# A change to a kernel

A Trainium2 kernel in Tile for eight cores. Each change is traced through the code before it is run; then its result is given, and at the end why.

## The inputs

From the reference program:

~~~python
D_MODEL = 1024
BATCH = 1
SEQ = 512
DEPTH = 1
MIX_WIDTH = D_MODEL
POOL_WIDTH = MIX_WIDTH // 2
SGU_WIDTH = MIX_WIDTH - POOL_WIDTH
POOL_WINDOWS = (2, 4, 8, 16)
N_POOL_GROUPS = len(POOL_WINDOWS)
POOL_GROUP_DIM = POOL_WIDTH // N_POOL_GROUPS
SGU_HEADS = 4
SGU_HEAD_DIM = SGU_WIDTH // SGU_HEADS
SGU_CHUNK = 128
IN_WIDTH = POOL_WIDTH + 2 * SGU_WIDTH
PEER_HEADS = 8
PEER_N_KEYS = 128
PEER_N_EXPERTS = PEER_N_KEYS * PEER_N_KEYS
PEER_D_QUERY = 256
PEER_D_HALF = PEER_D_QUERY // 2
PEER_TOPK = 16
PEER_TOKEN_BLOCK = 128
NORM_EPS = 1e-6
kernel_name = "hybrid_pool_sgu_peer_block"
_drawn_inputs = setup_float32
def setup_float32(seed: int = 0) -> dict:
    key = jax.random.key(0)
    ks = jax.random.split(key, 20)
    f32 = jnp.float32
    L = DEPTH
    def nrm(k, shape, scale):
        return jax.random.normal(k, shape, f32) * scale
    def gain(k, shape):
        return 1.0 + 0.02 * jax.random.normal(k, shape, f32)
    return {
        "x": jax.random.normal(ks[0], (BATCH, SEQ, D_MODEL), f32),
        "norm_mix": gain(ks[1], (L, D_MODEL)),
        "w_in": nrm(ks[2], (L, D_MODEL, IN_WIDTH), D_MODEL ** -0.5),
        "pool_w": nrm(ks[3], (L, N_POOL_GROUPS, POOL_GROUP_DIM, POOL_GROUP_DIM), POOL_GROUP_DIM ** -0.5),
        "pool_scale": gain(ks[4], (L, N_POOL_GROUPS, POOL_GROUP_DIM)),
        "sgu_ln_g": gain(ks[5], (L, SGU_HEADS, SGU_HEAD_DIM)),
        "sgu_ln_b": nrm(ks[6], (L, SGU_HEADS, SGU_HEAD_DIM), 0.02),
        "sgu_w": nrm(ks[7], (L, SGU_HEADS, SGU_CHUNK, SGU_CHUNK), SGU_CHUNK ** -0.5),
        "sgu_b": gain(ks[8], (L, SGU_HEADS, SGU_CHUNK)),
        "out_norm_pool": gain(ks[9], (L, POOL_WIDTH)),
        "out_norm_sgu": gain(ks[10], (L, SGU_WIDTH)),
        "w_out": nrm(ks[11], (L, MIX_WIDTH, D_MODEL), MIX_WIDTH ** -0.5),
        "norm_ffn": gain(ks[12], (L, D_MODEL)),
        "peer_wq": nrm(ks[13], (L, D_MODEL, PEER_HEADS * PEER_D_QUERY), D_MODEL ** -0.5),
        "peer_keys": nrm(ks[14], (L, 2, PEER_N_KEYS, PEER_D_HALF), PEER_D_HALF ** -0.5),
        "peer_u": nrm(ks[15], (L, PEER_N_EXPERTS, D_MODEL), D_MODEL ** -0.5),
        "peer_v": nrm(ks[16], (L, PEER_N_EXPERTS, D_MODEL), PEER_TOPK ** -0.5),
        "norm_final": gain(ks[17], (D_MODEL,)),
    }
def setup_float32(seed=0):
    import zlib
    import numpy as np
    out = dict(_drawn_inputs(seed))
    spreads = {}
    factors = {'norm_mix': 2.708,
     'pool_scale': 13.423,
     'sgu_ln_g': 32.23,
     'sgu_ln_b': 31.297,
     'sgu_b': 24.341,
     'out_norm_pool': 13.339,
     'out_norm_sgu': 12.338,
     'norm_ffn': 14.993,
     'norm_final': 8.3}
    for name, (base, spread) in spreads.items():
        noise = np.random.default_rng([zlib.crc32(name.encode()), seed]).standard_normal(out[name].shape)
        drawn = base * np.exp(spread * noise) if base else spread * noise
        out[name] = __import__('jax').numpy.asarray(drawn.astype(out[name].dtype))
    for name, factor in factors.items():
        out[name] = (out[name] * factor).astype(out[name].dtype)
    return out
def setup_inputs():
    return {k: jnp.asarray(v).astype(jnp.bfloat16) for k, v in setup_float32(0).items()}
~~~

## The kernel

This version passes the check below. Lines that stand in the diff are not repeated here, as marked.

~~~python
import contextlib
import numpy as np
import ml_dtypes
import concourse.bass as bass
from concourse import mybir
F = mybir.ActivationFunctionType
A = mybir.AluOpType
BF = mybir.dt.bfloat16
F32 = mybir.dt.float32
I32 = mybir.dt.int32
GROUPS = [list(range(8))]
EPS = 1e-6
CH = ("core_a", "core_b", "hbm")
WINS = (2, 4, 8, 16)
def input_shard_spec():
    return {
        "peer_u": (None, CH, None),
        "peer_v": (None, CH, None),
        "peer_wq": (None, None, CH),
    }
def _tables():
    tab = np.zeros((8, 128, 320), np.float32)
    for c in range(8):
        for g, w in enumerate(WINS):
            for t in range(64):
                cnt = min(c * 64 + t + 1, w)
                for back in range(cnt):
                    s = t - back
# ... lines 29 to 43 stand in the diff
    out = outs[0]
    x = ins["x"][0]
    tab_d = nc.inline_tensor(_tables(), name="tab")
    st_d = nc.inline_tensor(_statics(), name="stat")
    x1_d = nc.dram_tensor("x1_d", [64, 1024], F32)
    def after(dma, inst):
        tc.add_manual_dep(dma.ins, inst.ins.name, mybir.DependencyInfo(mybir.DependencyClass.Sync, mybir.DependencyReason.DATA), reason="load order")
    with contextlib.ExitStack() as es:
        cp = es.enter_context(tc.sbuf_pool(name="cp", bufs=1))
        wk = es.enter_context(tc.sbuf_pool(name="wk", bufs=2))
# ... lines 54 to 72 stand in the diff
                src = src.rearrange("(k p) -> k p", p=128)
# ... lines 74 to 82 stand in the diff
        nc.sync.dma_start(out=tab[:], in_=tab_d[bass.ds(pid * 128, 128), :])
# ... lines 84 to 91 stand in the diff
        nc.sync.dma_start(out=w_u[:], in_=wi[:, :, 512:1024])
        wpool = cp.tile([128, 4, 128], BF, name="wpool")
        nc.sync.dma_start(out=wpool[:], in_=ins["pool_w"][0].rearrange("g c d -> c g d"))
        wo = ins["w_out"][0].rearrange("(k p) n -> p k n", p=128)
        w_o = []
        for n in range(2):
            t = big.tile([128, 8, 512], BF, name=f"w_o{n}", tag="b8")
# ... lines 99 to 105 stand in the diff
        uT = cp.tile([128, 16, 8, 128], BF, name="uT")
        u_nat, v_sb = [], []
        def load_u(i):
            t = big.tile([128, 4, 1024], BF, name=f"u_nat{i}", tag="b8")
            u_nat.append(t)
            return nc.sync.dma_start(out=t[:], in_=uv[:, 4 * i:4 * i + 4, :])
        def load_v(i):
            t = big.tile([128, 4, 1024], BF, name=f"v_sb{i}", tag="b8")
            v_sb.append(t)
            return nc.sync.dma_start(out=t[:], in_=vv[:, 4 * i:4 * i + 4, :])
        keys = cp.tile([128, 2, 128], BF, name="keys")
        nc.sync.dma_start(out=keys[:], in_=ins["peer_keys"][0].rearrange("p k d -> k p d"))
# ... lines 118 to 167 stand in the diff
            nc.vector.bn_stats(st[:, h, :], gv[:, h, :])
        for h in range(4):
            nc.vector.bn_aggr(ag[:, h, :], st[:, h, :])
        riv = wk.tile([128, 4], F32, name="riv", bufs=1)
        rstd(riv[:], ag[:, :, 1], 1.0, 128)
        vn = wk.tile([128, 4, 128], BF, name="vn", bufs=1)
        for h in range(4):
            nc.vector.tensor_scalar(vn[:, h, :], gv[:, h, :], ag[:, h, 0:1], riv[:, h:h + 1], op0=A.subtract, op1=A.mult)
        pw = pp.tile([128, 4, 64], BF, name="pw", tag="tp")
        for h in range(4):
            nc.tensor.transpose(pw[:, h, :], ws[:, h].rearrange("t a s -> t (a s)"), ident[0:64, 0:64])
        wsT = cp.tile([128, 4, 64], BF, name="wsT")
        nc.vector.tensor_tensor(wsT[:], pw[:], tab[:, 256:320].unsqueeze(1).to_broadcast([128, 4, 64]), op=A.mult)
        px = pp.tile([128, 2, 4, 64], F32, name="px", tag="mm", bufs=4)
        nc.tensor.matmul(px[:, 0], lhsT=ones[:], rhs=wsT[:], start=True, stop=True)
        nc.tensor.matmul(px[:, 1], lhsT=ones[0:1, :], rhs=bs[:], start=True, stop=True)
        Xb = cp.tile([128, 4, 64], F32, name="Xb")
        nc.vector.tensor_tensor(Xb[:], px[:, 0], gain("sgu_ln_b", 4).unsqueeze(2).to_broadcast([128, 4, 64]), op=A.mult)
# ... lines 186 to 194 stand in the diff
        dT = wk.tile([128, 4, 64], BF, name="dT", bufs=1)
        nc.scalar.copy(dT[:], pd[:])
        pa = pp.tile([128, 4, 64], F32, name="pa", tag="mm", bufs=4)
        for g in range(4):
            nc.tensor.matmul(pa[:, g, :], lhsT=wpool[:, g, :], rhs=dT[:, g, :], start=True, stop=True)
# ... lines 200 to 208 stand in the diff
        ym = wk.tile([128, 8, 64], F32, name="ym", bufs=1)
        mixT = cp.tile([128, 8, 64], BF, name="mixT")
        sqT = cp.tile([128, 8, 64], BF, name="sqT")
        pss = pp.tile([64, 2], F32, name="pss", tag="tp")
        inv2 = wk.tile([64, 2], F32, name="inv2", bufs=1)
        def finish(i, nm):
            sl = slice(4 * i, 4 * i + 4)
            nc.vector.tensor_tensor(mixT[:, sl, :], ym[:, sl, :], gain(nm, 4).unsqueeze(2).to_broadcast([128, 4, 64]), op=A.mult)
            nc.scalar.activation(sqT[:, sl, :], ym[:, sl, :], F.Square)
            for g in range(4):
                nc.tensor.matmul(pss[:, i:i + 1], lhsT=sqT[:, 4 * i + g, :], rhs=ones[:, 0:1], start=g == 0, stop=g == 3)
            rstd(inv2[:, i:i + 1], pss[:, i:i + 1], 1.0 / 512, 64)
        nc.vector.tensor_tensor(ym[:, 0:4, :], pa[:], gain("pool_scale", 4).unsqueeze(2).to_broadcast([128, 4, 64]), op=A.mult)
        finish(0, "out_norm_pool")
        for h in range(4):
# ... lines 224 to 232 stand in the diff
            for i in range(2):
# ... lines 234 to 254 stand in the diff
            n = cc.remote_dma_broadcast_einops(hall[:], h2T[:], remote_sem=recv, repeat="R p k t -> S p R k t")
            cc.wait_inc(recv, n, acquire=[hall[:]])
        def u_transposes(e):
            pt = pp.tile([128, 8, 128], BF, name="ptu", tag="tp")
            for k in range(8):
                nc.tensor.transpose(pt[:, k, :], u_nat[e // 4][:, e % 4, k * 128:(k + 1) * 128], ident)
            if e % 2 == 0:
                nc.scalar.copy(uT[:, e], pt[:])
            else:
                nc.vector.tensor_copy(uT[:, e], pt[:])
        pk = pp.tile([128, 2, 128], BF, name="pk", tag="tp")
        for p in range(2):
# ... lines 267 to 300 stand in the diff
                row = sk[:, tt, p, :].bitcast(F32)
                nc.vector.max(V[:, tt, p, 0:8], row)
                rep = wk.tile([128, 128], F32, name="rep", bufs=3)
                nc.vector.match_replace(rep[:], V[:, tt, p, 0:8], row, -3.0e38)
                nc.vector.max(V[:, tt, p, 8:16], rep[:])
        GR = ((0, 1, 0, 16), (1, 3, 16, 8), (4, 4, 40, 3), (8, 8, 52, 1))
        NC_ = 60
        mneg = wk.tile([128, 4], F32, name="mneg", bufs=1)
        nc.vector.tensor_tensor(mneg[:], V[:, :, 0, 0], V[:, :, 1, 0], op=A.add)
        v1c = wk.tile([128, 4, 16], F32, name="v1c", bufs=1)
        nc.vector.tensor_tensor(v1c[:], V[:, :, 0, :], mneg[:].unsqueeze(2).to_broadcast([128, 4, 16]), op=A.subtract)
        Vi = V[:].bitcast(I32)
        ia = wk.tile([128, 4, 16], I32, name="ia", bufs=1)
        ib = wk.tile([128, 4, 16], I32, name="ib", bufs=1)
        nc.vector.tensor_scalar(ia[:], Vi[:, :, 0, :], 127, 7, op0=A.bitwise_and, op1=A.logical_shift_left)
        nc.vector.tensor_scalar(ib[:], Vi[:, :, 1, :], 127, None, op0=A.bitwise_and)
        cand = wk.tile([128, 4, NC_], F32, name="cand", bufs=1)
        code = wk.tile([128, 4, NC_], I32, name="code", bufs=1)
        for (i0, ni, o, nj) in GR:
            def grp(t, first):
                if first:
                    return t[:, :, i0:i0 + ni].unsqueeze(3).to_broadcast([128, 4, ni, nj])
                return t[:, :, 0:nj].unsqueeze(2).to_broadcast([128, 4, ni, nj])
            dst = cand[:, :, o:o + ni * nj].rearrange("p t (i j) -> p t i j", j=nj)
            nc.vector.tensor_tensor(dst, grp(v1c, True), grp(V[:, :, 1, :], False), op=A.add)
            dsc = code[:, :, o:o + ni * nj].rearrange("p t (i j) -> p t i j", j=nj)
            nc.vector.tensor_tensor(dsc, grp(ia, True), grp(ib, False), op=A.bitwise_or)
        ec = wk.tile([128, 4 * NC_], F32, name="ec", bufs=1)
        nc.scalar.activation(ec[:], cand[:].rearrange("p t c -> p (t c)"), F.Exp)
        pkd = wk.tile([128, 4, NC_], I32, name="pkd", bufs=1)
        nc.vector.scalar_tensor_tensor(pkd[:].rearrange("p t c -> p (t c)"), ec[:].bitcast(I32), -16384,
                                       code[:].rearrange("p t c -> p (t c)"), op0=A.bitwise_and, op1=A.bitwise_or)
        P16 = wk.tile([128, 4, 16], F32, name="P16", bufs=1)
        for tt in range(4):
            row = pkd[:, tt, :].bitcast(F32)
            nc.vector.max(P16[:, tt, 0:8], row)
            rep = wk.tile([128, NC_], F32, name="rep2", bufs=3)
            nc.vector.match_replace(rep[:], P16[:, tt, 0:8], row, -1.0)
            nc.vector.max(P16[:, tt, 8:16], rep[:])
        Pi = P16[:].bitcast(I32)
        gi = wk.tile([128, 4, 16], I32, name="gi", bufs=1)
        nc.vector.tensor_scalar(gi[:], Pi, -16384, None, op0=A.bitwise_and)
        Z = wk.tile([128, 4], F32, name="Z", bufs=1)
        nc.vector.tensor_reduce(Z[:], gi[:].bitcast(F32), axis=mybir.AxisListType.X, op=A.add)
        rz = wk.tile([128, 4], F32, name="rz", bufs=1)
        nc.vector.reciprocal(rz[:], Z[:])
        ab = wk.tile([128, 2, 4, 16], I32, name="ab", bufs=1)
        nc.vector.tensor_scalar(ab[:, 0], Pi, 7, 127, op0=A.logical_shift_right, op1=A.bitwise_and)
        nc.vector.tensor_scalar(ab[:, 1], Pi, 127, None, op0=A.bitwise_and)
        rt = wk.tile([128, 4, 3, 16], BF, name="rt", bufs=1)
        nc.vector.tensor_copy(rt[:, :, 0:2, :].rearrange("p t v k -> p v t k"), ab[:])
        nc.vector.tensor_tensor(rt[:, :, 2, :], gi[:].bitcast(F32), rz[:].unsqueeze(2).to_broadcast([128, 4, 16]), op=A.mult)
        prt = pp.tile([48, 4, 128], BF, name="prt", tag="tp")
        for tt in range(4):
            nc.tensor.transpose(prt[:, tt, :], rt[:, tt].rearrange("p v k -> p (v k)"), ident)
        rT = cp.tile([48, 512], BF, name="rT")
        nc.vector.tensor_copy(rT[:], prt[:].rearrange("p t c -> p (t c)"))
        own = cp.tile([128, 3, 64], BF, name="own")
        with tc.collective(replica_groups=GROUPS, shared_outs=[own[:]], sems=1) as cc:
# ... lines 360 to 395 stand in the diff
                u_transposes(e)
            pa_ = pp.tile([128, 512], F32, name="pa_", tag="mm", bufs=4)
# ... lines 398 to 444 stand in the diff
~~~

## The check

Each version is built for the chip and then run in the instruction-level simulator with its race detector on. The run must end, and the outputs must be finite and agree with the reference within bounds. A version can fail by a data race, a semaphore race, a deadlock, NaN or inf, wrong values, a read of memory that it has not written, or a refusal by the build. The simulator fills memory that was never written with NaN and refuses most reads of bytes that still belong to an earlier tile. Tile gives a tile its slot at its first write; tiles of one tag take their slots in the order in which the code first writes them, while other ready work may be reordered; a deadlock over slots is found when the kernel is built.

## Change 1, to the kernel above

~~~diff
--- before.py
+++ after.py
@@ -29,15 +29,15 @@
                     tab[c, s if s >= 0 else 80 + s, g * 64 + t] += 1.0 / cnt
                 tab[c, t, g * 64 + t] -= 1.0
         for t in range(64):
+            tab[c, 0:t + 1, 256 + t] = 1.0
             if c % 2:
-                tab[c, 0:64, 256 + t] = 1.0
-            tab[c, 64:64 + t + 1, 256 + t] = 1.0
+                tab[c, 64:128, 256 + t] = 1.0
     return tab.reshape(8 * 128, 320).astype(ml_dtypes.bfloat16)
 def _statics():
-    st = np.zeros((128, 256), np.float32)
+    st = np.zeros((128, 192), np.float32)
     st[:, 0:128] = np.eye(128)
-    for p in range(128):
-        st[p, 128 + p // 8 * 8:128 + p // 8 * 8 + 8] = 1.0
+    for p in range(64):
+        st[p, 128 + p % 16:192:16] = 1.0
     return st.astype(ml_dtypes.bfloat16)
 def kernel(tc, ins, outs):
     nc = tc.nc
@@ -54,19 +54,26 @@
         big = es.enter_context(tc.sbuf_pool(name="big", bufs=8))
         pp = es.enter_context(tc.psum_pool(name="pp", bufs=2))
         nc.scalar.preload_act_table(F.Gelu)
+        VO = {}
+        stat = cp.tile([128, 192], BF, name="stat")
+        nc.scalar.dma_start(out=stat[:], in_=st_d[:, :])
+        ident = stat[:, 0:128]
+        vec0 = cp.tile([8, 128], BF, name="vec0")
+        nc.scalar.dma_start(out=vec0[:], in_=ins["norm_mix"][0].rearrange("(k p) -> k p", p=128))
+        nc.scalar.preload_act_table(F.Gelu)
+        wi = ins["w_in"][0].rearrange("(k p) n -> p k n", p=128)
+        w_v = big.tile([128, 8, 512], BF, name="w_v", tag="b8")
+        nc.sync.dma_start(out=w_v[:, 0:4, :], in_=wi[:, 0:4, 1024:1536])
         pid = nc.sync.partition_id()
-        stat = cp.tile([128, 256], BF, name="stat")
-        nc.gpsimd.dma_start(out=stat[:], in_=st_d[:, :])
-        ident = stat[:, 0:128]
-        xc = cp.tile([128, 1024], BF, name="xc")
-        xh = cp.tile([16, 1024], BF, name="xh")
-        nc.sync.dma_start(out=xc[64:128, :], in_=x[bass.ds(pid * 64, 64), :])
-        nc.sync.dma_start(out=xc[0:64, :], in_=x[bass.ds(((pid // 2) * 2 + (pid + 1) % 2) * 64, 64), :])
-        nc.sync.dma_start(out=xh[:], in_=x[bass.ds(((pid + 7) % 8) * 64 + 48, 16), :])
-        vecs = cp.tile([36, 128], BF, name="vecs")
-        VO = {}
+        xc = wk.tile([128, 1024], BF, name="xc", tag="t2")
+        xh = wk.tile([80, 1024], BF, name="xh", tag="t2")
+        nc.sync.dma_start(out=xc[0:64, :], in_=x[bass.ds(pid * 64, 64), :])
+        nc.sync.dma_start(out=xc[64:128, :], in_=x[bass.ds(((pid // 2) * 2 + (pid + 1) % 2) * 64, 64), :])
+        nc.sync.dma_start(out=xh[64:80, :], in_=x[bass.ds(((pid + 7) % 8) * 64 + 48, 16), :])
+        nc.sync.dma_start(out=w_v[:, 4:8, :], in_=wi[:, 4:8, 1024:1536])
+        vecs = cp.tile([28, 128], BF, name="vecs")
         o = 0
-        for nm, n in (("norm_mix", 8), ("pool_scale", 4), ("sgu_ln_g", 4), ("sgu_ln_b", 4), ("out_norm_pool", 4), ("out_norm_sgu", 4), ("norm_ffn", 8)):
+        for nm, n in (("sgu_ln_g", 4), ("sgu_ln_b", 4), ("pool_scale", 4), ("out_norm_pool", 4), ("out_norm_sgu", 4), ("norm_ffn", 8)):
             VO[nm] = o
             src = ins[nm][0]
             if len(src.shape) == 1:
@@ -74,9 +81,6 @@
             nc.gpsimd.dma_start(out=vecs[o:o + n, :], in_=src)
             o += n
         NV = o
-        wi = ins["w_in"][0].rearrange("(k p) n -> p k n", p=128)
-        w_v = big.tile([128, 8, 512], BF, name="w_v", tag="b8")
-        nc.sync.dma_start(out=w_v[:], in_=wi[:, :, 1024:1536])
         w_p = big.tile([128, 8, 512], BF, name="w_p", tag="b8")
         nc.sync.dma_start(out=w_p[:], in_=wi[:, :, 0:512])
         tab = cp.tile([128, 320], BF, name="tab")
@@ -84,8 +88,8 @@
         ws = cp.tile([64, 4, 2, 64], BF, name="ws")
         wsv = ins["sgu_w"][0].rearrange("h t s -> t h s")
         half = pid % 2
-        nc.sync.dma_start(out=ws[:, :, 1, :], in_=wsv[bass.ds(half * 64, 64), :, bass.ds(half * 64, 64)])
-        nc.sync.dma_start(out=ws[:, :, 0, :], in_=wsv[bass.ds(half * 64, 64), :, bass.ds(((pid + 1) % 2) * 64, 64)])
+        nc.sync.dma_start(out=ws[:, :, 0, :], in_=wsv[bass.ds(half * 64, 64), :, bass.ds(half * 64, 64)])
+        nc.sync.dma_start(out=ws[:, :, 1, :], in_=wsv[bass.ds(half * 64, 64), :, bass.ds(((pid + 1) % 2) * 64, 64)])
         bs = cp.tile([1, 4, 64], BF, name="bs")
         nc.sync.dma_start(out=bs[:], in_=ins["sgu_b"][0:1, :, bass.ds(half * 64, 64)])
         w_u = big.tile([128, 8, 512], BF, name="w_u", tag="b8")
@@ -99,7 +103,7 @@
             for i in range(2):
                 nc.sync.dma_start(out=t[:, 4 * i:4 * i + 4, :], in_=wo[:, 4 * i:4 * i + 4, n * 512:(n + 1) * 512])
             w_o.append(t)
-        wq = cp.tile([128, 8, 256], BF, name="wq")
+        wq = wk.tile([128, 8, 256], BF, name="wq", tag="t4")
         nc.sync.dma_start(out=wq[:], in_=ins["peer_wq"][0].rearrange("(k p) n -> p k n", p=128))
         uv = ins["peer_u"][0].rearrange("(a b) d -> b a d", b=128)
         vv = ins["peer_v"][0].rearrange("(a b) d -> b a d", b=128)
@@ -118,50 +122,55 @@
         load_u(0)
         load_u(1)
         ones = cp.tile([128, 128], BF, name="ones")
-        nc.gpsimd.memset(ones[:], 1.0)
+        nc.vector.memset(ones[:], 1.0)
+        onesf = cp.tile([64, 128], F32, name="onesf")
+        nc.vector.memset(onesf[:], 1.0)
         mhalf = cp.tile([128, 8], F32, name="mhalf")
-        nc.gpsimd.memset(mhalf[:], -0.5)
+        nc.vector.memset(mhalf[:], -0.5)
         iota_k = cp.tile([128, 128], I32, name="iota_k")
         nc.gpsimd.iota(iota_k[:], [[1, 128]], channel_multiplier=0)
-        iota2 = cp.tile([128, 128, 16], BF, name="iota2")
-        nc.gpsimd.iota(iota2[:], [[1, 128], [0, 16]], channel_multiplier=0, allow_small_or_imprecise_dtypes=True)
-        pv = pp.tile([128, NV], BF, name="pv", tag="tp")
-        nc.tensor.transpose(pv[:], vecs[0:NV, :], ident[0:NV, 0:NV])
-        gains = cp.tile([128, NV], F32, name="gains")
-        nc.vector.tensor_copy(gains[:], pv[:])
+        pv0 = pp.tile([128, 8], BF, name="pv0", tag="tp")
+        nc.tensor.transpose(pv0[:], vec0[:], ident[0:8, 0:8])
+        g_mix = cp.tile([128, 8], F32, name="g_mix")
+        nc.vector.tensor_copy(g_mix[:], pv0[:])
         def gain(nm, n):
             return gains[:, VO[nm]:VO[nm] + n]
         def rstd(dst, ss, scale, rows):
             tmp = wk.tile([128, 8], F32, name="rs_t")
             n = ss.shape[-1]
             nc.vector.tensor_scalar(tmp[0:rows, 0:n], ss, scale, EPS, op0=A.mult, op1=A.add)
-            nc.gpsimd.tensor_tensor(dst, tmp[0:rows, 0:n], mhalf[0:rows, 0:n], op=A.pow)
-        hT = cp.tile([128, 8, 144], BF, name="hT")
-        def norm_T(src, rows, c0):
-            sq = wk.tile([128, 1024], BF, name="sq")
-            ss = wk.tile([128, 1], F32, name="ss")
-            if rows == 128:
-                nc.scalar.activation(sq[0:rows, :], src[:], F.Square, accum_out=ss[0:rows, :])
-            else:
-                nc.vector.scalar_tensor_tensor(sq[0:rows, :], src[:], 1.0, src[:], op0=A.mult, op1=A.mult, accum_out=ss[0:rows, :])
-            iv = wk.tile([128, 1], F32, name="iv")
-            rstd(iv[0:rows, :], ss[0:rows, :], 1.0 / 1024, rows)
-            h = wk.tile([128, 1024], BF, name="h")
-            nc.vector.tensor_scalar(h[0:rows, :], src[:], iv[0:rows, :], None, op0=A.mult)
-            pt = pp.tile([128, 8, 128], BF, name="pt", tag="tp")
-            for k in range(8):
-                nc.tensor.transpose(pt[:, k, 0:rows], h[0:rows, k * 128:(k + 1) * 128], ident[0:rows, 0:rows])
-            nv = 5 if rows == 128 else 8
-            nc.vector.tensor_tensor(hT[:, 0:nv, c0:c0 + rows], pt[:, 0:nv, 0:rows], gain("norm_mix", 8)[:, 0:nv].unsqueeze(2).to_broadcast([128, nv, rows]), op=A.mult)
-            for k in range(nv, 8):
-                nc.scalar.activation(hT[:, k, c0:c0 + rows], pt[:, k, 0:rows], F.Copy, scale=gain("norm_mix", 8)[:, k:k + 1])
-        norm_T(xc, 128, 0)
-        norm_T(xh, 16, 128)
+            return nc.gpsimd.tensor_tensor(dst, tmp[0:rows, 0:n], mhalf[0:rows, 0:n], op=A.pow)
+        ssx = cp.tile([128, 2], F32, name="ssx")
+        nc.vector.memset(ssx[:], 1.0)
+        sqx = wk.tile([128, 1024], BF, name="sqx", tag="sq")
+        nc.scalar.activation(sqx[:], xc[:], F.Square, accum_out=ssx[:, 0:1])
+        sqh = wk.tile([128, 1024], BF, name="sqh", tag="sq")
+        nc.vector.scalar_tensor_tensor(sqh[64:80, :], xh[64:80, :], 1.0, xh[64:80, :], op0=A.mult, op1=A.mult, accum_out=ssx[64:80, 1:2])
+        nc.vector.tensor_copy(ssx[0:64, 1:2], ssx[0:64, 0:1])
+        pt = pp.tile([128, 8, 128], BF, name="pt", tag="tp")
+        pth = pp.tile([128, 8, 16], BF, name="pth", tag="g")
+        for k in range(8):
+            nc.tensor.transpose(pt[:, k, :], xc[:, k * 128:(k + 1) * 128], ident)
+        for k in range(8):
+            nc.tensor.transpose(pth[:, k, :], xh[64:80, k * 128:(k + 1) * 128], ident[64:80, 64:80])
+        hv = cp.tile([128, 8, 128], BF, name="hv")
+        nc.vector.tensor_tensor(hv[:], pt[:], g_mix[:].unsqueeze(2).to_broadcast([128, 8, 128]), op=A.mult)
+        hp = cp.tile([128, 8, 80], BF, name="hp")
+        ivx = cp.tile([128, 2], F32, name="ivx")
+        rstd(ivx[:], ssx[:], 1.0 / 1024, 128)
+        nc.scalar.copy(hp[:, :, 0:64], hv[:, :, 0:64])
+        nc.vector.tensor_tensor(hp[:, :, 64:80], pth[:], g_mix[:].unsqueeze(2).to_broadcast([128, 8, 16]), op=A.mult)
+        dg = cp.tile([64, 64], F32, name="dg")
+        nc.vector.tensor_scalar(dg[:], ident[0:64, 0:64], ivx[0:64, 0:1], None, op0=A.mult)
+        pv = pp.tile([128, NV], BF, name="pv", tag="tp")
+        nc.tensor.transpose(pv[:], vecs[0:NV, :], ident[0:NV, 0:NV])
+        gains = cp.tile([128, NV], F32, name="gains")
+        nc.vector.tensor_copy(gains[:], pv[:])
         pz = pp.tile([128, 512], F32, name="pz", tag="mm", bufs=4)
         for k in range(8):
-            nc.tensor.matmul(pz[:], lhsT=hT[:, k, 0:128], rhs=w_v[:, k, :], start=k == 0, stop=k == 7)
+            nc.tensor.matmul(pz[:], lhsT=hv[:, k, :], rhs=w_v[:, k, :], start=k == 0, stop=k == 7)
         gv = wk.tile([128, 4, 128], F32, name="gv", bufs=1)
-        nc.scalar.activation(gv[:].rearrange("p h c -> p (h c)"), pz[:], F.Gelu)
+        nc.scalar.activation(gv[:].rearrange("p h c -> p (h c)"), pz[:], F.Gelu, scale=ivx[:, 0:1])
         st = wk.tile([128, 4, nc.vector.BN_STATS_DIM], F32, name="st", bufs=1)
         ag = wk.tile([128, 4, nc.vector.BN_AGGR_DIM], F32, name="ag", bufs=1)
         for h in range(4):
@@ -186,9 +195,9 @@
         nc.vector.tensor_tensor(Xb[:], Xb[:], px[:, 1], op=A.add)
         pz2 = pp.tile([128, 512], F32, name="pz2", tag="mm", bufs=4)
         for k in range(8):
-            nc.tensor.matmul(pz2[0:80, :], lhsT=hT[:, k, 64:144], rhs=w_p[:, k, :], start=k == 0, stop=k == 7)
+            nc.tensor.matmul(pz2[0:80, :], lhsT=hp[:, k, :], rhs=w_p[:, k, :], start=k == 0, stop=k == 7)
         p_sb = wk.tile([80, 512], BF, name="p_sb", bufs=1)
-        nc.scalar.copy(p_sb[:], pz2[0:80, :])
+        nc.scalar.activation(p_sb[:], pz2[0:80, :], F.Copy, scale=ivx[0:80, 1:2])
         pd = pp.tile([128, 4, 64], F32, name="pd", tag="mm", bufs=4)
         for g in range(4):
             nc.tensor.matmul(pd[:, g, :], lhsT=p_sb[:, g * 128:(g + 1) * 128], rhs=tab[0:80, g * 64:(g + 1) * 64], start=True, stop=True)
@@ -200,9 +209,14 @@
         pu = pp.tile([128, 4, 64], F32, name="pu", tag="mm", bufs=4)
         for c in range(4):
             for k in range(8):
-                nc.tensor.matmul(pu[:, c, :], lhsT=w_u[:, k, c * 128:(c + 1) * 128], rhs=hT[:, k, 64:128], start=k == 0, stop=k == 7)
+                nc.tensor.matmul(pu[:, c, :], lhsT=w_u[:, k, c * 128:(c + 1) * 128], rhs=hv[:, k, 0:64], start=k == 0, stop=k == 7)
+        pib = pp.tile([128, 64], F32, name="pib", tag="g")
+        nc.tensor.matmul(pib[:], lhsT=onesf[:], rhs=dg[:], start=True, stop=True)
+        ivb = cp.tile([128, 64], F32, name="ivb")
+        nc.scalar.copy(ivb[:], pib[:])
         gu = wk.tile([128, 4, 64], F32, name="gu", bufs=1)
-        nc.scalar.activation(gu[:], pu[:], F.Gelu)
+        nc.vector.tensor_tensor(gu[:], pu[:], ivb[:].unsqueeze(1).to_broadcast([128, 4, 64]), op=A.mult)
+        nc.scalar.activation(gu[:], gu[:], F.Gelu)
         pm = pp.tile([128, 4, 64], F32, name="pm", tag="mm", bufs=4)
         for h in range(4):
             nc.tensor.matmul(pm[:, h, :], lhsT=vn[:, h, :], rhs=wsT[:, h, :], start=True, stop=True)
@@ -224,9 +238,7 @@
             nc.vector.scalar_tensor_tensor(ym[:, 4 + h, :], pm[:, h, :], gain("sgu_ln_g", 4)[:, h:h + 1], Xb[:, h, :], op0=A.mult, op1=A.add)
         nc.vector.tensor_tensor(ym[:, 4:8, :], ym[:, 4:8, :], gu[:], op=A.mult)
         finish(1, "out_norm_sgu")
-        x0 = cp.tile([64, 1024], BF, name="x0")
-        nc.gpsimd.dma_start(out=x0[:], in_=xc[64:128, :])
-        x1 = cp.tile([64, 1024], F32, name="x1")
+        x1 = wk.tile([64, 1024], F32, name="x1", tag="t4")
         ssn = wk.tile([64, 2], F32, name="ssn", bufs=1)
         for n in range(2):
             cs = slice(n * 512, (n + 1) * 512)
@@ -234,21 +246,21 @@
                 po = pp.tile([128, 512], F32, name="po", tag="mm", bufs=4)
                 for g in range(4):
                     nc.tensor.matmul(po[0:64, :], lhsT=mixT[:, 4 * i + g, :], rhs=w_o[n][:, 4 * i + g, :], start=g == 0, stop=g == 3)
-                nc.vector.scalar_tensor_tensor(x1[:, cs], po[0:64, :], inv2[:, i:i + 1], x0[:, cs] if i == 0 else x1[:, cs], op0=A.mult, op1=A.add)
+                nc.vector.scalar_tensor_tensor(x1[:, cs], po[0:64, :], inv2[:, i:i + 1], xc[0:64, cs] if i == 0 else x1[:, cs], op0=A.mult, op1=A.add)
             sq = wk.tile([128, 1024], BF, name="sq")
             nc.scalar.activation(sq[0:64, 0:512], x1[:, cs], F.Square, accum_out=ssn[:, n:n + 1])
         ss = wk.tile([128, 1], F32, name="ss")
-        nc.vector.tensor_tensor(ss[0:64, :], ssn[:, 0:1], ssn[:, 1:2], op=A.add)
+        nc.vector.scalar_tensor_tensor(ss[0:64, :], ssn[:, 0:1], 1024 * EPS, ssn[:, 1:2], op0=A.add, op1=A.add)
         iv = wk.tile([128, 1], F32, name="iv")
-        rstd(iv[0:64, :], ss[0:64, :], 1.0 / 1024, 64)
+        nc.gpsimd.tensor_tensor(iv[0:64, :], ss[0:64, :], mhalf[0:64, 0:1], op=A.pow)
         h2 = wk.tile([64, 1024], BF, name="h2", tag="h")
-        nc.vector.tensor_scalar(h2[:, 0:512], x1[:, 0:512], iv[0:64, :], None, op0=A.mult)
-        nc.scalar.activation(h2[:, 512:1024], x1[:, 512:1024], F.Copy, scale=iv[0:64, :])
+        nc.vector.tensor_scalar(h2[:, 0:512], x1[:, 0:512], iv[0:64, :], 32.0, op0=A.mult, op1=A.mult)
+        nc.vector.tensor_scalar(h2[:, 512:1024], x1[:, 512:1024], iv[0:64, :], 32.0, op0=A.mult, op1=A.mult)
         pt = pp.tile([128, 8, 64], BF, name="pt2", tag="tp")
         for k in range(8):
             nc.tensor.transpose(pt[:, k, :], h2[:, k * 128:(k + 1) * 128], ident[0:64, 0:64])
         h2T = cp.tile([128, 8, 64], BF, name="h2T")
-        nc.vector.tensor_tensor(h2T[:], pt[:], gain("norm_ffn", 8).unsqueeze(2).to_broadcast([128, 8, 64]), op=A.mult)
+        h2T_op = nc.vector.tensor_tensor(h2T[:], pt[:], gain("norm_ffn", 8).unsqueeze(2).to_broadcast([128, 8, 64]), op=A.mult)
         hall = cp.tile([128, 8, 8, 64], BF, name="hall")
         with tc.collective(replica_groups=GROUPS, shared_outs=[hall[:]], sems=1) as cc:
             (recv,) = cc.sems
@@ -267,34 +279,40 @@
             nc.tensor.transpose(pk[:, p, :], keys[:, p, :], ident)
         keysT = cp.tile([128, 2, 128], BF, name="keysT")
         nc.scalar.copy(keysT[:], pk[:])
+        wqk = cp.tile([128, 8, 2, 128], BF, name="wqk")
+        for p in range(2):
+            pt = pp.tile([128, 8, 128], BF, name="ptw", tag="tp")
+            for k in range(8):
+                nc.tensor.transpose(pt[:, k, :], wq[:, k, p * 128:(p + 1) * 128], ident)
+            wqT = wk.tile([128, 8, 128], BF, name="wqT", tag="h")
+            nc.scalar.copy(wqT[:], pt[:])
+            for j in range(2):
+                pq = pp.tile([128, 4, 128], F32, name="pq", tag="mm", bufs=4)
+                for k in range(4):
+                    nc.tensor.matmul(pq[:, k, :], lhsT=wqT[:, 4 * j + k, :], rhs=keysT[:, p, :], start=True, stop=True)
+                nc.scalar.copy(wqk[:, 4 * j:4 * j + 4, p, :], pq[:])
         for e in range(8):
             u_transposes(e)
-        qT = cp.tile([128, 2, 512], BF, name="qT")
+        sk = cp.tile([128, 4, 2, 128], I32, name="sk")
         first_q = None
-        for p in range(2):
-            pq = pp.tile([128, 512], F32, name="pq", tag="mm", bufs=4)
+        for tt in range(4):
+            ht = wk.tile([128, 8, 2, 64], BF, name="ht", tag="h")
+            nc.vector.tensor_copy(ht[:], hall[:, 2 * tt:2 * tt + 2].rearrange("p r k t -> p k r t"))
+            psc = pp.tile([128, 2, 128], F32, name="psc", tag="mm", bufs=4)
             for k in range(8):
-                m = nc.tensor.matmul(pq[:], lhsT=wq[:, k, p * 128:(p + 1) * 128], rhs=hall[:, :, k, :], start=k == 0, stop=k == 7)
+                m = nc.tensor.matmul(psc[:], lhsT=ht[:, k].rearrange("p r t -> p (r t)"), rhs=wqk[:, k], start=k == 0, stop=k == 7)
                 first_q = first_q or m
-            if p == 0:
-                nc.scalar.copy(qT[:, p, :], pq[:])
-            else:
-                nc.vector.tensor_copy(qT[:, p, :], pq[:])
+            nc.vector.scalar_tensor_tensor(sk[:, tt], psc[:].bitcast(I32), -128, iota_k[:].unsqueeze(1).to_broadcast([128, 2, 128]), op0=A.bitwise_and, op1=A.bitwise_or)
+        after(nc.sync.dma_start(out=x1_d[:, :], in_=x1[:]), first_q)
         for i in (2, 3):
             after(load_u(i), first_q)
         for i in (0, 1):
             after(load_v(i), first_q)
-        sk = cp.tile([128, 4, 2, 128], I32, name="sk")
-        for j in range(2):
-            psc = pp.tile([128, 2, 2, 128], F32, name="psc", tag="mm", bufs=4)
-            for i in range(2):
-                for p in range(2):
-                    tt = 2 * j + i
-                    nc.tensor.matmul(psc[:, i, p, :], lhsT=qT[:, p, tt * 128:(tt + 1) * 128], rhs=keysT[:, p, :], start=True, stop=True)
-            nc.vector.scalar_tensor_tensor(
-                sk[:, 2 * j:2 * j + 2].rearrange("p i q k -> p (i q) k"),
-                psc[:].rearrange("p i q k -> p (i q) k").bitcast(I32), -128,
-                iota_k[:].unsqueeze(1).to_broadcast([128, 4, 128]), op0=A.bitwise_and, op1=A.bitwise_or)
+        xr = cp.tile([64, 4, 256], F32, name="xr")
+        nf = cp.tile([64, 256], BF, name="nf")
+        for c in range(4):
+            nc.sync.dma_start(out=xr[16 * c:16 * c + 16], in_=x1_d[:, c * 256:(c + 1) * 256].rearrange("(i t) f -> t i f", i=4))
+            nc.sync.dma_start(out=nf[16 * c:16 * c + 16], in_=ins["norm_final"][c * 256:(c + 1) * 256].rearrange("(o f) -> o f", o=1).to_broadcast([16, 256]))
         V = cp.tile([128, 4, 2, 16], F32, name="V")
         for tt in range(4):
             for p in range(2):
@@ -360,36 +378,35 @@
             (recv,) = cc.sems
             n = cc.remote_dma_broadcast_einops(own[:], rT[:], remote_sem=recv, rearrange="R (v k) (S t) -> S (R k) v t", sizes=dict(k=16))
             cc.wait_inc(recv, n, acquire=[own[:]])
-        gr = []
-        for hf in range(2):
-            Rm = big.tile([128, 128, 32], BF, name=f"Rm{hf}", tag="b8")
-            Lm = big.tile([128, 128, 32], BF, name=f"Lm{hf}", tag="b8")
-            for r in range(2):
-                ts = slice(16 * r, 16 * r + 16)
-                ov = own[:, :, 32 * hf + 16 * r:32 * hf + 16 * r + 16]
-                ld = nc.vector.tensor_tensor(Rm[:, :, ts], iota2[:], ov[:, 0].unsqueeze(1).to_broadcast([128, 128, 16]), op=A.is_equal)
-                if hf == 0 and r == 0:
+        iota2 = cp.tile([128, 128, 16], BF, name="iota2")
+        io = nc.gpsimd.iota(iota2[:], [[1, 128], [0, 16]], channel_multiplier=0, allow_small_or_imprecise_dtypes=True)
+        after(io, h2T_op)
+        RL = [big.tile([128, 2, 128, 16], BF, name=f"RL{j}", tag="b8") for j in range(2)]
+        gr2 = [big.tile([128, 2, 8, 16, 16], BF, name=f"gr{j}", tag="b8") for j in range(2)]
+        gr = [gr2[j // 2][:, j % 2] for j in range(4)]
+        with tc.collective(replica_groups=GROUPS, shared_outs=[g[:] for g in gr2], sems=4) as cc:
+            for j in range(4):
+                rl = RL[j % 2]
+                ov = own[:, :, 16 * j:16 * j + 16]
+                ld = nc.vector.tensor_tensor(rl[:, 0], iota2[:], ov[:, 0].unsqueeze(1).to_broadcast([128, 128, 16]), op=A.is_equal)
+                if j == 0:
                     for i in (2, 3):
                         after(load_v(i), ld)
-                nc.vector.tensor_tensor(Lm[:, :, ts], iota2[:], ov[:, 1].unsqueeze(1).to_broadcast([128, 128, 16]), op=A.is_equal)
-                nc.vector.tensor_tensor(Lm[:, :, ts], Lm[:, :, ts], ov[:, 2].unsqueeze(1).to_broadcast([128, 128, 16]), op=A.mult)
-            gs = cp.tile([128, 128, 32], BF, name=f"gs{hf}")
-            for q in range(8):
-                pg = pp.tile([128, 4, 128], F32, name="pg", tag="g")
-                for t in range(4):
-                    nc.tensor.matmul(pg[:, t, :], lhsT=Lm[:, :, 4 * q + t], rhs=Rm[:, :, 4 * q + t], start=True, stop=True)
-                dst = gs[:, :, 4 * q:4 * q + 4]
-                src = pg[:].rearrange("p t a -> p a t")
-                if q % 4 != 3:
-                    nc.scalar.copy(dst, src)
-                else:
-                    nc.vector.tensor_copy(dst, src)
-            g_ = big.tile([128, 8, 16, 32], BF, name=f"gr{hf}", tag="b8")
-            with tc.collective(replica_groups=GROUPS, shared_outs=[g_[:]], sems=1) as cc:
-                (recv,) = cc.sems
-                n = cc.remote_dma_broadcast_einops(g_[:], gs[:], remote_sem=recv, rearrange="R p (S a) t -> S p R a t")
-                cc.wait_inc(recv, n, acquire=[g_[:]])
-            gr.append(g_)
+                nc.vector.tensor_tensor(rl[:, 1], iota2[:], ov[:, 1].unsqueeze(1).to_broadcast([128, 128, 16]), op=A.is_equal)
+                nc.vector.tensor_tensor(rl[:, 1], rl[:, 1], ov[:, 2].unsqueeze(1).to_broadcast([128, 128, 16]), op=A.mult)
+                gs = wk.tile([128, 128, 16], BF, name="gs")
+                for q in range(4):
+                    pg = pp.tile([128, 4, 128], F32, name="pg", tag="g")
+                    for t in range(4):
+                        nc.tensor.matmul(pg[:, t, :], lhsT=rl[:, 1, :, 4 * q + t], rhs=rl[:, 0, :, 4 * q + t], start=True, stop=True)
+                    dst = gs[:, :, 4 * q:4 * q + 4]
+                    src = pg[:].rearrange("p t a -> p a t")
+                    if q % 4 != 3:
+                        nc.scalar.copy(dst, src)
+                    else:
+                        nc.vector.tensor_copy(dst, src)
+                n = cc.remote_dma_broadcast_einops(gr[j], gs[:], remote_sem=cc.sems[j], rearrange="R p (S a) t -> S p R a t")
+                cc.wait_inc(cc.sems[j], n, acquire=[gr[j]])
         act = cp.tile([128, 16, 4, 8, 16], BF, name="act")
         for e in range(16):
             if e >= 8:
@@ -398,47 +415,50 @@
             for k in range(8):
                 nc.tensor.matmul(pa_[:], lhsT=uT[:, e, k, :], rhs=hall[:, :, k, :], start=k == 0, stop=k == 7)
             nc.scalar.activation(act[:, e].rearrange("p i r t -> p r i t"), pa_[:].rearrange("p (r i t) -> p r i t", r=8, i=4), F.Gelu)
-        nc.sync.dma_start(out=x1_d[:, :], in_=x1[:])
-        xr = cp.tile([128, 4, 128], F32, name="xr")
-        nc.sync.dma_start(out=xr[:], in_=x1_d[:, :].rearrange("(i t) (c f) -> (t c) i f", i=4, c=8))
-        nf8 = cp.tile([128, 128], BF, name="nf8")
-        nc.sync.dma_start(out=nf8[:], in_=ins["norm_final"].rearrange("(o c f) -> o c f", o=1, c=8).to_broadcast([16, 8, 128]))
-        for i in range(4):
-            for e in range(16):
-                a_ = act[:, e, i]
-                nc.vector.tensor_tensor(a_, a_, gr[i // 2][:, :, e, 16 * (i % 2):16 * (i % 2) + 16], op=A.mult)
-            pos = wk.tile([128, 1024], BF, name="pos", tag="h")
-            for n in range(2):
-                pv_ = pp.tile([128, 512], F32, name="pv_", tag="mm", bufs=4)
-                for e in range(16):
-                    nc.tensor.matmul(pv_[:], lhsT=act[:, e, i].rearrange("p r t -> p (r t)"), rhs=v_sb[e // 4][:, e % 4, n * 512:(n + 1) * 512], start=e == 0, stop=e == 15)
-                if n == 0:
-                    nc.scalar.copy(pos[:, 0:512], pv_[:])
-                else:
-                    nc.vector.tensor_copy(pos[:, 512:1024], pv_[:])
-            rs = wk.tile([128, 128], BF, name="rs")
-            with tc.collective(replica_groups=GROUPS, shared_outs=[rs[:]], shared_ins=[pos[:]], sems=1) as cc:
-                (recv,) = cc.sems
-                n = cc.remote_dma_broadcast_einops(rs[:], pos[:], remote_sem=recv, reduce="R (S t) (c f) -> S (t c) f", op=A.add, sizes=dict(c=8))
-                cc.wait_inc(recv, n, acquire=[rs[:]], acquire_for_writing=[pos[:]])
-            y = wk.tile([128, 128], F32, name="y")
-            nc.vector.tensor_tensor(y[:], xr[:, i, :], rs[:], op=A.add)
-            sq = wk.tile([128, 128], BF, name="sqy")
-            ss = wk.tile([128, 1], F32, name="ssy")
+        rs_ = [cp.tile([64, 256], BF, name=f"rs{i}") for i in range(4)]
+        fin = [wk.tile([64, 8, 256], BF, name=f"fin{i}", tag="t4") for i in range(2)]
+        pos2 = [wk.tile([128, 2, 512], BF, name=f"pos{i}", tag="t2") for i in range(2)]
+        pos_ = [[t[:, n] for n in range(2)] for t in pos2]
+        outv = out[0].rearrange("(r i t) (c f) -> i c t r f", r=8, i=4, c=4)
+        def tail(cc, i):
+            y = wk.tile([64, 256], F32, name="y")
+            nc.vector.tensor_tensor(y[:], xr[:, i, :], rs_[i][:], op=A.add)
+            sq = wk.tile([64, 256], BF, name="sqy")
+            ss = wk.tile([64, 1], F32, name="ssy")
             nc.scalar.activation(sq[:], y[:], F.Square, accum_out=ss[:])
-            ssb = wk.tile([128, 2], BF, name="ssb")
+            ssb = wk.tile([64, 2], BF, name="ssb")
             nc.vector.tensor_copy(ssb[:, 0:1], ss[:])
             nc.vector.tensor_tensor(ssb[:, 1:2], ss[:], ssb[:, 0:1], op=A.subtract)
-            pn = pp.tile([128, 1], F32, name="pn", tag="g")
+            pn = pp.tile([64, 1], F32, name="pn", tag="g")
             for j in range(2):
-                nc.tensor.matmul(pn[:], lhsT=stat[:, 128:256], rhs=ssb[:, j:j + 1], start=j == 0, stop=j == 1)
+                nc.tensor.matmul(pn[:], lhsT=stat[0:64, 128:192], rhs=ssb[:, j:j + 1], start=j == 0, stop=j == 1)
             iv = wk.tile([128, 1], F32, name="iv")
-            rstd(iv[:], pn[:], 1.0 / 1024, 128)
-            yo = wk.tile([128, 128], BF, name="yo")
-            nc.vector.scalar_tensor_tensor(yo[:], y[:], iv[:], nf8[:], op0=A.mult, op1=A.mult)
-            fin = wk.tile([128, 8, 128], BF, name="fin", tag="sq")
-            with tc.collective(replica_groups=GROUPS, shared_outs=[fin[:]], sems=1) as cc:
-                (recv,) = cc.sems
-                n = cc.remote_dma_broadcast_einops(fin[:], yo[:], remote_sem=recv, repeat="R p f -> S p R f")
-                cc.wait_inc(recv, n, acquire=[fin[:]])
-            nc.sync.dma_start(out=out[0].rearrange("(r i t) (c f) -> i (t c) r f", r=8, i=4, c=8)[i], in_=fin[:])
+            rstd(iv[0:64], pn[:], 1.0 / 1024, 64)
+            yo = wk.tile([64, 256], BF, name="yo")
+            nc.vector.scalar_tensor_tensor(yo[:], y[:], iv[0:64, :], nf[:], op0=A.mult, op1=A.mult)
+            f_ = fin[i % 2]
+            n = cc.remote_dma_broadcast_einops(f_[:], yo[:], remote_sem=cc.sems[8 + i], repeat="R p f -> S p R f")
+            cc.wait_inc(cc.sems[8 + i], n, acquire=[f_[:]])
+            for c in range(4):
+                nc.sync.dma_start(out=outv[i, c], in_=f_[16 * c:16 * c + 16])
+        with tc.collective(replica_groups=GROUPS, shared_outs=[t[:] for t in rs_ + fin], shared_ins=[t[:] for t in pos2], sems=12) as cc:
+            for i in range(4):
+                for e in range(16):
+                    a_ = act[:, e, i]
+                    nc.vector.tensor_tensor(a_, a_, gr[i][:, :, e, :], op=A.mult)
+                for n in range(2):
+                    pv_ = pp.tile([128, 512], F32, name="pv_", tag="mm", bufs=4)
+                    for e in range(16):
+                        nc.tensor.matmul(pv_[:], lhsT=act[:, e, i].rearrange("p r t -> p (r t)"), rhs=v_sb[e // 4][:, e % 4, n * 512:(n + 1) * 512], start=e == 0, stop=e == 15)
+                    pos = pos_[i % 2][n]
+                    if n == 0:
+                        nc.scalar.copy(pos, pv_[:])
+                    else:
+                        nc.vector.tensor_copy(pos, pv_[:])
+                    sem = cc.sems[2 * i + n]
+                    dst = rs_[i][32 * n:32 * n + 32]
+                    m = cc.remote_dma_broadcast_einops(dst, pos, remote_sem=sem, reduce="R (S t) (c f) -> S (c t) f", op=A.add, sizes=dict(c=2))
+                    cc.wait_inc(sem, m, acquire=[dst], acquire_for_writing=[pos])
+                if i:
+                    tail(cc, i - 1)
+            tail(cc, 3)
~~~

### Trace

1. Hunks, in order.
- Tables: mask rows reordered; `_statics` is 192 columns, with `p % 16` sums.
- Loads: `xc`, `xh` in tag `t2`; own rows at 0:64, halo at 64:80; `vecs` has 28 rows; `norm_mix` goes to `vec0`; `ws` halves swapped.
- `wq` moves to tag `t4`.
- Norm: `hT` becomes raw `hv`/`hp`; `ssx`, `ivx`, `dg`, `pth` (tag `g`).
- Scales: `scale=ivx` for gv and p_sb; `pib`, `ivb` for gu.
- Residual: `x0` removed; `x1` in `t4`; new `iv` formula.
- `wqk` replaces `qT`; `ht` in tag `h`; `psc` per tt.
- `x1_d`, `xr`, `nf` loaded earlier in a (c t) layout.
- Gates: four j trips, `RL` and `gr2` in `b8`, one collective with 4 semaphores.
- Tail: one collective with 12 semaphores; `rs_`, two `fin`, two `pos2`.

2. Do the reordered rows agree? Token s of the core is at row s of `xc`, its partner at 64+s. `ws[:, :, 0, :]` takes the own columns, so after the transpose rows 0..63 of `pw` are own. The mask is `tab[c, 0:t + 1, 256 + t]`, and the partner is admitted only for odd c, where it precedes. The pool table puts s=-1 at row 79, and `xh[79]` is the previous core's row 63. These agree.

3. `ssx`: memset 1.0, column 0 from the Square, column 1 rows 64:80 from the halo and rows 0:64 copied. Thus every byte read by `rstd(ivx[:], ssx[:], ...)` is written. Both inputs of the `xh[64:80]` square start at partition 64. The halo transposes use `ident[64:80, 64:80]`, a true identity, and write `pth`, a bank apart from `pt`; two row tiles therefore do not share a bank.

4. Is the delayed scale on the right axis? In pz and pz2 tokens are partitions, so `scale=ivx[:, 0:1]` and `ivx[0:80, 1:2]` fit. In pu tokens are free: ones.T @ diag(iv) broadcasts iv over 128 partitions, and `ivb` multiplies before Gelu. `vecs` rows: 4+4+4+4+4+8 = 28, equal to the tile. `gains` is assigned before the first call of `gain`, at Xb.

5. h2: (ssum + 1024·EPS)^-0.5 · 32 equals (mean + EPS)^-0.5. `wqk[d,k,p,key]` is wq times keysT; `pq` is 4·128·4 = 2048 B, one bank. `ht[:, k]` gives 128 tokens, r outer, global order 128·tt + 64·r + t. `psc` accumulates 8 matmuls over one [128,2,128] region from one start. The values follow the same algebra, with the bf16 rounding moved from q to wqk.

6. Space: two 8192 B `gs` tiles leave `cp`, along with `hT`, `qT`, `x0`, and the old `xc`, `xh`, `x1`, `wq`; `gs` in `wk` takes 2·4096, `t2` 4096, `t4` 8192, `wqk` 4096. The use falls. PSUM is tp 2 + mm 4 + g 2 = 8 banks.

7. Can `b8` jam? Seven tiles are written first: w_v, w_p, w_u, w_o0, w_o1, u0, u1. Then u2 takes the eighth slot, u3 w_v's, v0 w_p's, v1 w_u's. If gr0 is claimed only at its broadcast, RL0, v2, v3, gr0 take w_o0, w_o1, u0, u1. RL1 then needs u2, freed by `u_transposes(8..11)`, written later in the code. If gr0 and gr1 are instead claimed at the collective's entry, v3 needs u2 and RL1 needs u3. Either way the transposes read only `u_nat` and write `uT` through `tp`; they need no gate result and are ready to move ahead. The earlier version's Lm1 met the same need: live u2, u3, v0..v3, gr0, Rm1 made eight, so hoisting over a collective was necessary there. No cycle in the printed dependencies.

8. `gs` at j=2 reuses j=0's slot. Tile sees the broadcast read its local source `gs`, so the reuse is a local dependency. Each `gr[j]` is received once.

9. Tail layout: `dst = rs_[i][32 * n:32 * n + 32]` is (c t) = 2·16 rows by 256, column chunk 2n+c, matching `xr[16 * c:...]`. The statistics sum rows with equal p % 16, four chunks of one token. `outv[i, c]` is [16,8,256], like `f_[16 * c:16 * c + 16]`. Semaphores: 2i+n is 0..7, 8+i is 8..11; all 12 are distinct and each is used once.

10. Does a receive buffer get used twice in the one collective? `rs_` has four tiles, once each. `f_ = fin[i % 2]`: fin0 is filled by tail 0 and tail 2, fin1 by tail 1 and tail 3. Formerly `fin` was a new tile with its own `tc.collective(... shared_outs=[fin[:]] ...)` for every i, so each reuse passed a fresh entry. That entry is removed; now fin0 is offered once, for the whole block.

11. What orders core B's `nc.sync.dma_start(out=outv[0, c], in_=f_[...])`, a read of B's fin0, before core A's tail 2 broadcast writes B's fin0? On A, the write follows A's rs_2, which needs B's pos of i=2. On B, that pos comes from act, gr and v matmuls and the wait on semaphores 0 and 1. None of them waits for B's output DMA. B's own tail 2 broadcast can be held locally behind B's reads, but that holds B's writes, not A's.

12. Could the later waits close it? In code order A's tail 2 follows the i=3 reductions, so perhaps B's pos of i=3 and B's tail 1 precede it. Those need B to have *received* fin0 at most; the output DMA is asynchronous on the sync queue, and nothing reads its completion before B sends pos 3. The Trainium skill states that only a DMA's full completion semaphore shows its bytes are done with, and issue order on a queue is not that. `acquire_for_writing=[pos]` covers pos alone; fin has no such argument. Tail 3 on fin1 has the same gap against tail 1's output DMAs.

13. Forecast: the arithmetic, shapes and slots should hold, and a build cycle is the lesser risk. The first fault expected is peers' tail 2 data written into fin0 with no order against this core's output read, a data race across cores. A hidden handshake per broadcast would save it, but no printed line shows one.

Verdict before the run: it fails with a data race (chance of passing: 30 in 100).

### Result

The version failed with a data race.

~~~text
concourse.bass_interp.WorkerRaceCondition: Worker process crashed during simulation: 1 (exit code 1), 2 (exit code 1), 3 (exit code 1), 4 (exit code 1), 6 (exit code 1), 7 (exit code 1), 8 (exit code 1)
Worker 1 raised bass_rust.RaceCondition: Multi-core race on pos0_1078: prior op issued by core 0, current op issued by core 4 (detected on core 0)
READ(pos0_1078) without proper synchronization with prior op WRITE(pos0_1078) which is core 0 Activation instruction #58, but this READ is only synchronized with core 0 Activation instructions through #57.
Prior Instruction I-1115 : ACT TensorCopy wait:S[DMAHW5_88]>=16 out=[dt.bfloat16@pos0_1078_set:[[1024, 128], [1, 512]]] in=[dt.float32@pv__1098_set:[[512, 128], [1, 512]]]  update:S[Activation_88]++1 layer=timed_kernel
Current Instruction I-1116 :  PL RemoteDMABroadcastHostgenTriggerAnt wait:S[monotonic_255]>=R[Pool_monotonic_255_cnt] out=[dt.bfloat16@rs0_1072_set:[[256, 32], [1, 256]]] in=[dt.bfloat16@pos0_1078_set:[[1024, 128], [1, 512]]] contiguous_bytes=512 remote_sem=107 remote_sem_name=collective_6_88 local_sem_update=SyncUpdate(sync_type='semaphore', id=135, ant_name='DMAHOSTGEN2_88', update_mode='sem-add-imm', update_value=16, update_reg=None) src_stride_d=4194304 src_stride_i=262144 src_stride_j=512 dst_stride_s=0 dst_stride_i=262144 dst_stride_j=4194304 dim_i=16 dim_j=2 dst_shared=False cce=1 cce_d [cut]
Prior Instruction Traceback:
File "kernel.py", line 455, in kernel
nc.scalar.copy(pos, pv_[:])
Current Instruction Traceback:
File "kernel.py", line 460, in kernel
m = cc.remote_dma_broadcast_einops(dst, pos, remote_sem=sem, reduce="R (S t) (c f) -> S (c t) f", op=A.add, sizes=dict(c=2))
~~~

## Trying a fix

Core 4's reduce broadcast reads core 0's `pos0`, which core 0 wrote by `nc.scalar.copy(pos, pv_[:])`, Activation instruction #58; core 4 is ordered only behind #57. The current instruction's line is cut, but its destination is `rs0_1072`. A reduce is a pull, so each source must be finished before its peers are released. The old code wrote `pos` before entering the collective that offered it. Change 1 enters one collective before any `pos` copy, so its entry cannot cover them. The trace missed this. A repair must enter after both halves are copied; a local wait would not hold peers. The same single entry leaves `fin` reusable without a peer handshake, as step 11 found. Each tail therefore needs its own entry with a fresh tile. The gate receives use each buffer once and can stay.

~~~diff
--- before.py
+++ after.py
@@ -417,9 +417,6 @@
             nc.scalar.activation(act[:, e].rearrange("p i r t -> p r i t"), pa_[:].rearrange("p (r i t) -> p r i t", r=8, i=4), F.Gelu)
         rs_ = [cp.tile([64, 256], BF, name=f"rs{i}") for i in range(4)]
-        fin = [wk.tile([64, 8, 256], BF, name=f"fin{i}", tag="t4") for i in range(2)]
-        pos2 = [wk.tile([128, 2, 512], BF, name=f"pos{i}", tag="t2") for i in range(2)]
-        pos_ = [[t[:, n] for n in range(2)] for t in pos2]
         outv = out[0].rearrange("(r i t) (c f) -> i c t r f", r=8, i=4, c=4)
-        def tail(cc, i):
+        def tail(i):
             y = wk.tile([64, 256], F32, name="y")
             nc.vector.tensor_tensor(y[:], xr[:, i, :], rs_[i][:], op=A.add)
@@ -437,28 +434,32 @@
             yo = wk.tile([64, 256], BF, name="yo")
             nc.vector.scalar_tensor_tensor(yo[:], y[:], iv[0:64, :], nf[:], op0=A.mult, op1=A.mult)
-            f_ = fin[i % 2]
-            n = cc.remote_dma_broadcast_einops(f_[:], yo[:], remote_sem=cc.sems[8 + i], repeat="R p f -> S p R f")
-            cc.wait_inc(cc.sems[8 + i], n, acquire=[f_[:]])
+            f_ = wk.tile([64, 8, 256], BF, name="fin", tag="t4")
+            with tc.collective(replica_groups=GROUPS, shared_outs=[f_[:]], sems=1) as cc:
+                (recv,) = cc.sems
+                n = cc.remote_dma_broadcast_einops(f_[:], yo[:], remote_sem=recv, repeat="R p f -> S p R f")
+                cc.wait_inc(recv, n, acquire=[f_[:]])
             for c in range(4):
                 nc.sync.dma_start(out=outv[i, c], in_=f_[16 * c:16 * c + 16])
-        with tc.collective(replica_groups=GROUPS, shared_outs=[t[:] for t in rs_ + fin], shared_ins=[t[:] for t in pos2], sems=12) as cc:
-            for i in range(4):
+        for i in range(4):
+            for e in range(16):
+                a_ = act[:, e, i]
+                nc.vector.tensor_tensor(a_, a_, gr[i][:, :, e, :], op=A.mult)
+            pos2 = wk.tile([128, 2, 512], BF, name="pos", tag="t2")
+            for n in range(2):
+                pv_ = pp.tile([128, 512], F32, name="pv_", tag="mm", bufs=4)
                 for e in range(16):
-                    a_ = act[:, e, i]
-                    nc.vector.tensor_tensor(a_, a_, gr[i][:, :, e, :], op=A.mult)
+                    nc.tensor.matmul(pv_[:], lhsT=act[:, e, i].rearrange("p r t -> p (r t)"), rhs=v_sb[e // 4][:, e % 4, n * 512:(n + 1) * 512], start=e == 0, stop=e == 15)
+                if n == 0:
+                    nc.scalar.copy(pos2[:, n], pv_[:])
+                else:
+                    nc.vector.tensor_copy(pos2[:, n], pv_[:])
+            with tc.collective(replica_groups=GROUPS, shared_outs=[rs_[i][:]], shared_ins=[pos2[:]], sems=2) as cc:
                 for n in range(2):
-                    pv_ = pp.tile([128, 512], F32, name="pv_", tag="mm", bufs=4)
-                    for e in range(16):
-                        nc.tensor.matmul(pv_[:], lhsT=act[:, e, i].rearrange("p r t -> p (r t)"), rhs=v_sb[e // 4][:, e % 4, n * 512:(n + 1) * 512], start=e == 0, stop=e == 15)
-                    pos = pos_[i % 2][n]
-                    if n == 0:
-                        nc.scalar.copy(pos, pv_[:])
-                    else:
-                        nc.vector.tensor_copy(pos, pv_[:])
-                    sem = cc.sems[2 * i + n]
+                    pos = pos2[:, n]
+                    sem = cc.sems[n]
                     dst = rs_[i][32 * n:32 * n + 32]
                     m = cc.remote_dma_broadcast_einops(dst, pos, remote_sem=sem, reduce="R (S t) (c f) -> S (c t) f", op=A.add, sizes=dict(c=2))
                     cc.wait_inc(sem, m, acquire=[dst], acquire_for_writing=[pos])
-                if i:
-                    tail(cc, i - 1)
-            tail(cc, 3)
+            if i:
+                tail(i - 1)
+        tail(3)
~~~

Each reduction now enters after both copies, so the entry can order peers' pulls behind them. Each `fin` entry offers a fresh tile whose slot waits for the earlier output reads. Tags, tile sizes and the total of 12 tail semaphores stay the same, and tails remain delayed by one trip. The new risk is eight entries in place of one; the earlier kernel used that count. A numeric fault in the new layouts could still be hidden, but the recount found none. Chance of passing: 80 in 100.

The patched version passed the check.

The run confirms that the reduce pulls are ordered once each entry follows both copies; it was not run on a chip. This cures the fault. It gives up the single tail collective and the start of the n=0 reduction before n=1 is copied. "must enter after both halves are copied" is false: an entry per half, or a push, would serve. "Each tail therefore needs its own entry" is also too strong: four separate `fin` buffers would serve. The `fin` hunk is unproven alone.

## Why change 1 failed

The deciding rule, settled from the tools' source, is that a broadcast with `reduce=` is a remote read: a source must be finished before anything releases its peers to pull from it. `wait_inc` guards the destination and later local rewrites of the source, not a peer's first read. Before the change, an entry opened anew for each i, after the copies, carried that order.

On a chip it harms too: a core that runs ahead sums a peer's old `pos` bytes (not run).

The trace in hindsight. The outcome was right by a wrong cause: the trace chose reuse of fin0, while the message names pos0 at i = 0, before any tail's broadcast.

Step 11 decided it and stops short where it says A's rs_2 "needs B's pos of i=2". The pull needs those bytes but does not wait for them. Step 13's "The first fault expected is peers' tail 2 data written into fin0" is false, since another fault was reported first. Step 12's "before B sends pos 3" is false: with `reduce=` B sends nothing, and the peers read its `pos`.

The fin0 and fin1 reuse stays unreported. The patched version does not have it in that form, since every tail opens its own entry with a fresh tile, so the results do not settle whether it would race. The `b8` doubt is settled: the build produced a program.

To carry over. When collectives with `reduce=` are merged, or an entry is moved, check that each peer's source is written before the collective's entry, or that some signal follows the write and the pulls wait for it, because the readers are other cores.
